# A change to a kernel

A Trainium2 kernel in Tile. Each change is traced through the code before it is run; then its result is given, and at the end why.

## The inputs

From the reference program:

~~~python
D_MODEL = 2048
BATCH = 1
SEQ = 1024
DEPTH = 1
NSA_HEADS = 16
NSA_GROUPS = 4
NSA_HEAD_DIM = 64
NSA_REP = NSA_HEADS // NSA_GROUPS
NSA_WIDTH = NSA_HEADS * NSA_HEAD_DIM
KV_WIDTH = NSA_GROUPS * NSA_HEAD_DIM
CMP_BLOCK = 32
CMP_STRIDE = 16
CMP_HIDDEN = 128
SEL_BLOCK = 64
SEL_TOPK = 8
WINDOW = 512
Q_BLOCK = 128
SSM_WIDTH = 1024
SSM_GROUP = 16
SSM_GROUPS = SSM_WIDTH // SSM_GROUP
SSM_STATE = 64
DT_MIN = 1e-3
DT_MAX = 1e-1
REL_BUCKETS = 32
REL_MAX_DIST = 128
DEEPNORM_ALPHA = (2 * DEPTH) ** 0.25
DEEPNORM_BETA = (8 * DEPTH) ** -0.25
LN_EPS = 1e-5
MASK_VALUE = -1e30
FORCE_VALUE = 1e4
IN_SPLITS = (NSA_WIDTH, 6 * KV_WIDTH, 3 * NSA_HEADS, NSA_WIDTH, SSM_WIDTH, SSM_WIDTH, D_MODEL, D_MODEL)
IN_WIDTH = sum(IN_SPLITS)
kernel_name = 'hybrid_nsa_s5_gated_block'
~~~

The reference program's inputs, by name, type and shape:

~~~text
x: float32 [1, 1024, 2048]
c: float32 [1, 2048]
w_ada: float32 [1, 2048, 6144]
b_ada: float32 [1, 6144]
w_in: float32 [1, 2048, 9776]
rel_bias: float32 [32, 16]
cmp_pos_k: float32 [1, 32, 64]
cmp_pos_v: float32 [1, 32, 64]
w_cmp_k1: float32 [1, 2048, 128]
w_cmp_k2: float32 [1, 128, 64]
w_cmp_v1: float32 [1, 2048, 128]
w_cmp_v2: float32 [1, 128, 64]
ssm_a_re: float32 [1, 64, 64]
ssm_a_im: float32 [1, 64, 64]
ssm_log_dt: float32 [1, 64]
ssm_b_re: float32 [1, 64, 64, 16]
ssm_b_im: float32 [1, 64, 64, 16]
ssm_c_re: float32 [1, 64, 16, 64]
ssm_c_im: float32 [1, 64, 16, 64]
ssm_d: float32 [1, 1024]
w_glu: float32 [1, 1024, 1024]
b_glu: float32 [1, 1024]
w_branch_nsa: float32 [1, 1024, 2048]
w_branch_ssm: float32 [1, 1024, 2048]
w_out: float32 [1, 2048, 2048]
ln_g: float32 [1, 2048]
ln_b: float32 [1, 2048]
~~~

## The kernel

This version passes the check below. Parts that the changes do not touch are left out, as marked.

~~~python
import math
from contextlib import ExitStack
import concourse.bass as bass
from concourse import mybir
F32 = mybir.dt.float32
F32R = mybir.dt.float32r
I32 = mybir.dt.int32
AF = mybir.ActivationFunctionType
ALU = mybir.AluOpType
AX = mybir.AxisListType
PSUM = bass.MemoryType.PSUM
DRAM = bass.MemoryType.DRAM
ADD, SUB, MUL, MAX, MIN = ALU.add, ALU.subtract, ALU.mult, ALU.max, ALU.min
D = 2048
T = 1024
KT = 16
H = 16
G = 4
NB = 8
ALPHA = 2.0 ** 0.25
EPS = 1e-5
NEG = 1e30
# ... lines 23 to 29 stand in the diff
def row_stats(nc, pool, st):
    V, S = nc.vector, nc.scalar
    mv = pool.tile([128, 2], F32, name="mv", tag="mv", bufs=2)
    V.bn_aggr(mv, st)
    v = pool.tile([128, 3], F32, name="rsd", tag="rsd", bufs=2)
    V.tensor_scalar(v[:, 0:1], mv[:, 1:2], EPS, None, op0=ADD)
    V.reciprocal(v[:, 1:2], v[:, 0:1])
    S.activation(v[:, 2:3], v[:, 1:2], AF.Sqrt)
    V.scalar_tensor_tensor(v[:, 1:2], v[:, 2:3], v[:, 2:3], v[:, 0:1], op0=MUL, op1=MUL)
    V.tensor_scalar(v[:, 1:2], v[:, 1:2], -0.5, 1.5, op0=MUL, op1=ADD)
    V.tensor_tensor(mv[:, 1:2], v[:, 2:3], v[:, 1:2], op=MUL)
    return mv
def _hybrid(es, tc, A, out):
    nc = tc.nc
    V, S, P, PE = nc.vector, nc.scalar, nc.gpsimd, nc.tensor
    ld, st_ = nc.sync.dma_start, nc.sync.dma_start
    rd = nc.sync.dma_start
    def f(ap):
        return ap.bitcast(F32)
    dp = es.enter_context(tc.tile_pool(name="dram", bufs=1, space=DRAM))
    def scratch(name, shape):
        return dp.tile(shape, F32, name=name)
    us_d = [scratch(f"us_d{i}", [8, 16, 8, 128]) for i in range(8)]
    y_d = [scratch(f"y_d{i}", [8, 16, 8, 128]) for i in range(8)]
    y2_d = [scratch(f"y2_d{i}", [128, T]) for i in range(8)]
    cin_d = [scratch(f"cin_d{i}", [128, 16, 64]) for i in range(4)]
    q_d = [scratch(f"q_d{i}", [64, 8, T]) for i in range(G)]
    k_d = [[scratch(f"k_d{w}_{g}", [2, 64, T]) for g in range(G)] for w in range(2)]
    v_d = [[[scratch(f"v_d{w}_{g}_{hf}", [128, 4, 128]) for hf in range(2)] for g in range(G)] for w in range(2)]
    za_d = [scratch(f"za_d{i}", [128, T]) for i in range(8)]
    zb_d = [scratch(f"zb_d{i}", [128, T]) for i in range(8)]
    ga_d = [scratch(f"ga_d{i}", [128, T]) for i in range(16)]
    gb_d = [scratch(f"gb_d{i}", [128, T]) for i in range(16)]
    gate_d = scratch("gate_d", [1, D])
    na_d = [scratch(f"na_d{i}", [128, 512]) for i in range(16)]
    m_d = [scratch(f"m_d{i}", [128, 512]) for i in range(16)]
    kcc_d = scratch("kcc_d", [128, G, 64])
    vcc_d = scratch("vcc_d", [64, G, 128])
    tz_d = [scratch(f"tz_d{g}", [4, 128, 384]) for g in range(G)]
    bf_d = scratch("bf_d", [128, 512])
# ... lines 70 to 75 stand in the diff
    ones = cst.tile([128, 128], F32, name="ones")
    V.memset(ones, 1.0)
    bada = cst.tile([128, KT, 2], F32, name="bada")
    ld(bada, A["bada"])
# ... lines 80 to 131 stand in the diff
            for i in range(2):
                V.bn_stats(st6[:, 2 * c + i], t[c][:, 512 * i:512 * i + 512])
        mv = row_stats(nc, p0, st6)
        for c in range(2):
            if c == 0:
                V.tensor_scalar(t[c], t[c], mv[:, 0:1], mv[:, 1:2], op0=SUB, op1=MUL)
            else:
                nm = p0.tile([128, 1], F32, name="nm", tag="nm", bufs=2)
# ... lines 140 to 288 stand in the diff
        ld(oh, A["onehot"][:, 384:])
# ... lines 290 to 303 stand in the diff
            for hf in range(2):
                cs = slice(512 * c + 256 * hf, 512 * c + 256 * hf + 256)
                o = gp[:, 256 * hf:256 * hf + 256]
                for u in range(4):
                    wg = stp.tile([128, 4, 256], F32, name="wg", tag="stg")
                    ld(wg, A["w_gate"][4 * u:4 * u + 4, :, cs].rearrange("k p c -> p k c"))
                    for i in range(4):
                        r = 32 * i
                        PE.matmul(o[r:r + 32], cP[:, 4 * u + i], wg[:, i], start=u == 0, stop=u == 3, tile_position=(0, r))
                    yield
            cs = slice(512 * c, 512 * c + 512)
            s = stage()
            t, b = s[:, :512], s[0:32, 512:]
            S.copy(t, gp)
            S.copy(b, gp[0:32])
            ld(b, A["b_gate"][0:1, cs].to_broadcast([32, 512]))
            g2 = bank()
            PE.matmul(g2[0:32], ones[:, 0:32], t, start=True, stop=True)
# ... lines 322 to 328 stand in the diff
    for n, w in (("ks", 0), ("kw", 1)):
        for i in range(2):
            jobs.append((TILES[n][i], ev_k, w, i))
# ... lines 332 to 387 stand in the diff
    def split(pool, src):
        hi = pool.tile([128, 512], F32R, name="op", tag="op")
        S.copy(hi, src)
        lo = pool.tile([128, 512], F32R, name="op", tag="op")
        V.tensor_tensor(lo, src, f(hi), op=SUB)
        return hi, lo
    def product(w, *sums, rp=None):
        for u in range(2):
            with tc.high_priority(offset=WPRI):
                hi, lo = w_unit(w[:, 4 * u:4 * u + 4], rp=rp)
            for ps, x in sums:
                for j in range(4):
                    k = 4 * u + j
                    PE.matmul(ps, hi[:, j], x[k][0], start=k == 0, stop=False)
                    PE.matmul(ps, hi[:, j], x[k][1], start=False, stop=False)
                    PE.matmul(ps, lo[:, j], x[k][0], start=False, stop=k == 7)
    def fetch(*srcs):
        t, c = stage(), 0
        for x in srcs:
            w = x.shape[-1]
            rd(t[:, c:c + w], x)
            c += w
        return t
    def operand(pool, srcs):
        x = []
        for hi_, lo_ in srcs:
            p = [pool.tile([128, 512], F32R, name="op", tag="op") for _ in range(2)]
            rd(f(p[0]), hi_)
            rd(f(p[1]), lo_)
            x.append(p)
        return x
    halves = [slice(0, 512), slice(512, 1024)]
    def glu(psum, pools, gp):
        x = [[], []]
        for k in range(8):
            t = fetch(y2_d[k])
            for hf in range(2):
                x[hf].append(split(pools[hf], t[:, halves[hf]]))
        for i in range(8):
            ps = [psum(), psum()]
            product(A["w_glu"][i], (ps[0], x[0]), (ps[1], x[1]))
            y2, zb = fetch(y2_d[i]), fetch(zb_d[i])
            for hf in range(2):
                t = gp.tile([128, 512], F32, name="t", tag="gt", bufs=2)
                S.activation(t, ps[hf], AF.Tanh, bias=hb[:, i:i + 1], scale=0.5)
                V.scalar_tensor_tensor(t, t, 1.0, y2[:, halves[hf]], op0=ADD, op1=MUL)
                V.tensor_tensor(t, t, zb[:, halves[hf]], op=MUL)
                hi = gp.tile([128, 512], F32R, name="hi", tag="ghi", bufs=2)
                lo = gp.tile([128, 512], F32R, name="lo", tag="glo", bufs=2)
# ... lines 437 to 455 left out
    def branch_nsa(psum, pool, hf, rp=None):
# ... lines 457 to 466 left out
    def merged(mp, srcs, load=False):
        m = []
        for t in srcs:
            hi = mp.tile([128, 512], F32R, name="m", tag="m")
            lo = mp.tile([128, 512], F32R, name="m", tag="m")
            if load:
                raw = mp.tile([128, 512], F32, name="mraw", tag="mraw", bufs=MR)
# ... lines 474 to 479 left out
    with (tc.tile_pool(name="at2", bufs=1, side="right") as ap,
          tc.tile_pool(name="opx", bufs=16, side="right") as opx, tc.tile_pool(name="aps2", bufs=1, space=PSUM) as aps):
        att = Attention(env, ap, aps, min(qb for _, qb in late), NB, dict(pw=PWB, psl=4, pt=3, s=PS_, t=PT, o=1, q=2, pc=2, k=2))
        def work():
# ... lines 484 to 488 left out
        w, n, grp = work(), 0, None
        for u, (g, qb) in enumerate(late):
            if g != grp:
                att.group(g)
                grp = g
# ... lines 494 to 496 left out
        for _ in w:
            pass
    mp = es.enter_context(tc.tile_pool(name="mp", bufs=32, side="right"))
    tl = es.enter_context(tc.tile_pool(name="tl", bufs=1, side="right"))
# ... lines 501 to 503 left out
    def out_tokens(m, hf, final, ahead=None):
        r = [tl.tile([128, D], F32, name="r", tag="r", bufs=5) for _ in range(4)]
        stt = [tl.tile([128, 4, 6], F32, name="stt", tag="stt", bufs=5) for _ in range(4)]
        def norm(b, last=False):
# ... lines 508 to 516 left out
        def times(a, mk, b, hi, lo, k):
# ... lines 518 to 520 left out
            PE.matmul(a, mk[1][:, t], hi, start=False, stop=k == KT - 1)
        kept = {}
        for c in range(4):
            cs = slice(512 * c, 512 * c + 512)
# ... lines 525 to 527 left out
            for bs in ((0, 1), (2, 3)) if split_up else (range(4),):
                acc = [psum_a() if c % 2 and b > 1 else psum_e() for b in bs]
                for k in range(KT):
                    if k in kept:
                        hi, lo = kept[k]
                    elif split_up and k >= 8:
                        raw = tl.tile([128, 512], F32, name="wraw", tag="wraw", bufs=3)
                        ld(raw, A["w_out"][k][:, cs])
                        hi, lo = kept[k] = split(opd, raw)
                    else:
                        with tc.high_priority(offset=WPRI):
                            hi, lo = w_unit(A["w_out"][k][:, cs], [128, 512], tl)
                    if split_up and k >= 8:
                        continue
                    for b, a in zip(bs, acc):
                        times(a, m[k], b, hi, lo, k)
                for b, a in zip(bs, acc):
                    for k in kept:
                        times(a, m[k], b, *kept[k], k)
                for b, a in zip(bs, acc):
                    x = fetch(A["x"][512 * hf + 128 * b:512 * hf + 128 * b + 128, cs])[:, :512]
                    V.tensor_tensor(r[b][:, cs], a, rows["gate"][:, cs], op=MUL)
# ... lines 550 to 555 left out
            for b in range(4):
                norm(b)
    n_ps = [0]
    def psum_ae():
        n_ps[0] += 1
        return psum_a() if n_ps[0] <= 2 else psum_e()
    m = [merged(mp, branch_nsa(psum_ae, opd, 1, tl))]
    rows = {n: tl.tile([128, D], F32, name=n) for n in ("ln_g", "ln_b", "gate")}
    for c in range(4):
        cs = slice(512 * c, 512 * c + 512)
        for n, t in rows.items():
# ... lines 567 to 573 stand in the diff
        return ap.bitcast(F32)
    def split(name, src, shape, bufs=1):
        hi = cp.tile(shape, F32R, name=name + "h", tag=name + "h", bufs=bufs)
        lo = cp.tile(shape, F32R, name=name + "l", tag=name + "l", bufs=bufs)
        S.copy(hi, src)
        V.tensor_tensor(lo, src, f(hi), op=SUB)
        return hi, lo
    for kind in range(2):
        n = "kv"[kind]
        raw = cp.tile([128, 8, G, 68], F32, name="craw", tag="craw")
        V.memset(raw[:, :, :, 64:68], 0.0)
        pos = cp.tile([128, 8, 2], F32, name="cpos", tag="cpos")
        ld(pos, A["pos_" + n])
        V.tensor_copy(raw[:, :, 0, 64:66], pos)
        for par in range(2):
            for g in range(G):
                rd(raw[64 * par:64 * par + 64, :, g, 0:64], cin_d[2 * kind + g // 2][64 * (g % 2):64 * (g % 2) + 64, par::2])
        t = split("ct", raw, [128, 8, G, 68])
        hid = bank()
# ... lines 593 to 599 stand in the diff
                o = hid[:, :264]
                PE.matmul(o, wh[:, j], a[0], start=i == 0, stop=False)
                PE.matmul(o, wh[:, j], a[1], start=False, stop=False)
                PE.matmul(o, wl[:, j], a[0], start=False, stop=i == 15)
        b = cp.tile([128, 1], F32, name="cb", tag="cb")
        S.copy(b, hid[:, 64:65])
        u_ = cp.tile([128, 256], F32, name="cu", tag="cu")
        V.tensor_scalar(u_.rearrange("p (g n) -> p g n", g=G), hid[:, :264].rearrange("p (g n) -> p g n", g=G)[:, :, 0:64],
                        b, None, op0=ADD)
        z = cp.tile([128, 256], F32, name="cz", tag="cz")
        V.tensor_tensor(z, u_, u_, op=MUL)
        V.tensor_scalar(z, z, 0.044715, 1.0, op0=MUL, op1=ADD)
        V.tensor_tensor(z, z, u_, op=MUL)
        S.activation(z, z, AF.Tanh, scale=math.sqrt(2 / math.pi))
        V.tensor_scalar(u_, u_, 0.5, None, op0=MUL)
        hd = cp.tile([128, G, 64], F32, name="chd", tag="chd")
        V.memset(hd, 0.0)
        V.scalar_tensor_tensor(hd[:, :, 0:NC], z.rearrange("p (g n) -> p g n", g=G)[:, :, 0:NC], 1.0,
                               u_.rearrange("p (g n) -> p g n", g=G)[:, :, 0:NC], op0=ADD, op1=MUL)
        if kind == 0:
            w2 = cp.tile([128, 128], F32, name="cw2", tag="cw2")
            ld(w2, A["w_k2"])
            w2h, w2l = split("cw2", w2, [128, 128])
            hh, hl = split("chs", hd, [128, G, 64])
            o = bank()
            ov = o[:, :256]
            hh, hl = (x.rearrange("p g n -> p (g n)") for x in (hh, hl))
            PE.matmul(ov, w2h, hh, start=True, stop=False)
            PE.matmul(ov, w2h, hl, start=False, stop=False)
            PE.matmul(ov, w2l, hh, start=False, stop=True)
            for i, x in enumerate(split("cko", ov, [128, 256])):
                rows = slice(64 * i, 64 * i + 64)
                st_(kcc_d[rows], f(x)[rows].rearrange("p (g n) -> p g n", g=G))
        else:
            w2 = cp.tile([128, 64], F32, name="cw2v", tag="cw2v")
            ld(w2, A["w_v2"])
            o = bank()
            for g in range(G):
                PE.matmul(o[0:64, 64 * g:64 * g + 64], hd[:, g], w2, start=True, stop=True)
            vo = cp.tile([64, G, 128], F32R, name="cvo")
            ov = o[0:64, :256].rearrange("p (g d) -> p g d", g=G)
            S.copy(vo[:, :, 0:64], ov)
            V.tensor_tensor(vo[:, :, 64:128], ov, f(vo[:, :, 0:64]), op=SUB)
            st_(vcc_d, f(vo))
class Attention:
    def __init__(self, env, pool, pspool, first, end, bufs):
        self.__dict__.update(env)
        self.pool, self.pspool, self.end, self.bufs = pool, pspool, end, bufs
        self.NK = 128 * end
        self.first = first
# ... lines 650 to 658 left out
    def tl(self, name, shape, dt=F32, kind=None, n=1):
        return self.pool.tile(shape, dt, name=name, tag=name, bufs=self.bufs.get(kind, n) if kind else n)
    def psum(self, tag):
        return self.pspool.tile([128, 512], F32, name="p" + tag, tag="p" + tag, bufs=self.bufs[tag])
    def group(self, g):
        V, rd, NK = self.nc.vector, self.rd, self.NK
        self.g = g
        def f(ap):
            return ap.bitcast(F32)
        if self.first == 0:
            self.window_keys(0, NK)
        self.KS = self.tl("ks", [128, NK], F32R, "k")
        rd(f(self.KS), self.k_d[0][g].rearrange("i d t -> (i d) t")[:, :NK])
        self.BN = self.tl("bn", [128, 4, 256], F32, "kv")
        t = self.tz_d[g]
        rd(self.BN, bass.AP(tensor=t.tensor, offset=t.offset + 127, ap=[[383, 128], [384 * 128, 4], [1, 256]]))
        self.VC = self.tl("vc", [64, 128], F32R, "kv")
        rd(f(self.VC), self.vcc_d[:, g])
        if self.BF is None:
            self.BF = self.tl("bf", [128, 384])
            t = self.bf_d
            rd(self.BF, bass.AP(tensor=t.tensor, offset=t.offset + 127, ap=[[511, 128], [1, 384]]))
        nb = NK // 128
        self.VS = self.tl("vs", [128, nb, 128], F32R, "kv")
        self.VW = self.tl("vw", [128, nb, 128], F32R, "kv")
        for v, t in ((self.VW, self.v_d[1][g]), (self.VS, self.v_d[0][g])):
            for hf in range(2):
                c = slice(4 * hf, min(4 * hf + 4, nb))
                rd(f(v)[:, c], t[hf][:, :c.stop - c.start])
        self.BC = self.tl("bc", [128, 4, 120 - 8 * self.first], F32, "kv")
        V.memset(self.BC[:, :, 0:48], 0.0)
        V.memset(self.BC[:, :, 63:], NEG)
        V.tensor_copy(self.BC[:, :, 48:63], self.BN[:, :, 31:256:16])
# ... lines 692 to 696 left out
    def scores(self, q, h, K, c0, total, cut):
        PE = self.nc.tensor
# ... lines 699 to 706 left out
    def unit(self, qb):
        nc, g = self.nc, self.g
        V, S, PE, P = nc.vector, nc.scalar, nc.tensor, nc.gpsimd
        rd, st_ = self.rd, self.st
        def f(ap):
            return ap.bitcast(F32)
# ... lines 713 to 715 left out
        za = self.tl("za", [128, 2, 128], F32, "q")
# ... lines 717 to 807 left out
        def flip(srcs, n):
            tp = self.psum("t")
# ... lines 810 to 833 left out
        def weigh(pr, blocks, rest=0):
            while len(blocks) > rest:
                bl = blocks[:2]
                del blocks[:2]
                hl = flip([t[h][:, 128 * i:128 * i + 128] for t, i, _ in bl for h in (2 * pr, 2 * pr + 1)], 128)
# ... lines 839 to 891 left out
        V.scalar_tensor_tensor(t, t, 0.5, za, op0=MUL, op1=MUL)
        hl = self.tl("ptl", [128, 512], F32R, "pt").rearrange("p (i r t) -> p i r t", i=2, r=2)
        hi, lo = hl[:, 0], hl[:, 1]
        S.copy(hi, t)
        V.tensor_tensor(lo, t, f(hi), op=SUB)
# ... lines 897 to 906 left out
TILES = _tiles()
class Ssm:
    def __init__(self, nc, tc, A, sc, ident, ld, rd, st_):
        self.nc, self.tc, self.A, self.sc = nc, tc, A, sc
        self.ident, self.ld, self.rd, self.st_ = ident, ld, rd, st_
    def tables(self, tp):
        nc, sc, A, ld = self.nc, self.sc, self.A, self.ld
        V, S = nc.vector, nc.scalar
        n_ = [0]
        turn = [False]
        def t():
            n_[0] += 1
            if turn[0]:
                return tp.tile([128, 32], F32, name="sst", tag="sst", bufs=20)
            return tp.tile([128, 32], F32, name=f"ss{n_[0]}")
# ... lines 922 to 925 left out
        def ts(a, s1, op0, s2=None, op1=None, o=None):
# ... lines 927 to 960 left out
        _, dt = exp(ldt)
# ... lines 962 to 981 left out
        ts(nr, 1.0, ADD, o=PW[0][:, :, 1])
        tt(mag, sn, MUL, PW[1][:, :, 1])
        lam = [[PW[i][:, :, j] for i in range(2)] for j in range(9)]
        turn[0] = True
        for j in range(2, 9):
            cmul(lam[j], lam[j // 2], lam[j - j // 2])
        turn[0] = False
# ... lines 989 to 994 left out
        rd = t()
# ... lines 996 to 1005 left out
        turn[0] = True
# ... lines 1007 to 1022 left out
    def block(self, sp, bank, b, us_d, y_d, y2_d, stage):
        nc, A, ld, rd, st_, ident = self.nc, self.A, self.ld, self.rd, self.st_, self.ident
        V, S, PE = nc.vector, nc.scalar, nc.tensor
        al = slice(4 * b, 4 * b + 4)
        def tl(tag, shape):
            return sp.tile(shape, F32, name=tag, tag=tag)
# ... lines 1029 to 1037 left out
        t1, t2 = tl("t1", [128, 4, 8, 16]), tl("t2", [128, 4, 8, 16])
        x1, x2 = tl("x1", [128, 4, 16]), tl("x2", [128, 4, 16])
# ... lines 1040 to 1050 left out
        def last(a):
# ... lines 1052 to 1055 left out
        tt(t1, mid(bb[0]), RV[0], MUL)
        tt(t2, mid(bb[1]), RV[1], MUL)
        tt(E[0], t1, t2, SUB)
        tt(t1, mid(bb[0]), RV[1], MUL)
        tt(t2, mid(bb[1]), RV[0], MUL)
        tt(E[1], t1, t2, ADD)
        W = [tl(f"v{i}", full) for i in range(2)]
        tt(t1, mid(C[0]), PW[0], MUL)
        tt(t2, mid(C[1]), PW[1], MUL)
        lo, hi = slice(0, 64), slice(64, 128)
        for h, rows in enumerate((lo, hi)):
            tt(W[h][lo], t1[rows], t2[rows], SUB)
        tt(t1, mid(C[0]), PW[1], MUL)
        tt(t2, mid(C[1]), PW[0], MUL)
        for h, rows in enumerate((lo, hi)):
            V.scalar_tensor_tensor(W[h][hi], t1[rows], -1.0, t2[rows], op0=MUL, op1=SUB)
# ... lines 1072 to 1076 left out
        kp = bank()
        ET = [tl(f"et{i}", [128, 4, 128]) for i in range(2)]
        for i in range(2):
            tp = bank()
            for a in range(4):
                PE.transpose(tp[:, 128 * a:128 * a + 128], E[i][:, a].rearrange("p s c -> p (s c)"), ident[:, :128])
            S.copy(ET[i], tp.rearrange("p (a x) -> p a x", a=4))
# ... lines 1084 to 1088 left out
        S.copy(ka[:, :112], kp[:, :112])
        V.scalar_tensor_tensor(ka[:, 112:128], self.dm, self.d[:, b:b + 1], kp[:, 112:128], op0=MUL, op1=ADD)
        Tz = tl("w4", [128, 8, 8, 16])
        for hf in range(2):
            wp = bank()
            for j in range(4):
                off = 16 * (7 - (4 * hf + j))
                PE.transpose(wp[:, 128 * j:128 * j + 128], ka[:, off:off + 128], ident[:, :128])
            S.copy(Tz[:, :, 4 * hf:4 * hf + 4], wp.rearrange("p (t g c) -> p g t c", t=4, g=8))
        X = [bank(), bank()]
        for i in range(2):
            for a in range(4):
# ... lines 1101 to 1107 stand in the diff
        for j in range(7):
            n = 1 << j
            u = [self.UP[i][:, al, j:j + 1].to_broadcast([128, 4, n]) for i in range(2)]
            a, c = slice(0, n), slice(n, 2 * n)
            tt(tv[0][:, :, a], R[0][:, :, a], u[0], MUL)
            tt(tv[1][:, :, a], R[1][:, :, a], u[1], MUL)
            tt(R[0][:, :, c], tv[0][:, :, a], tv[1][:, :, a], SUB)
            tt(tv[0][:, :, a], R[0][:, :, a], u[1], MUL)
            tt(tv[1][:, :, a], R[1][:, :, a], u[0], MUL)
            tt(R[1][:, :, c], tv[0][:, :, a], tv[1][:, :, a], ADD)
        Xv = [x.rearrange("p (a m) -> p a m", a=4) for x in X]
        Gt = [tl(f"e{i}", [128, 4, 128]) for i in range(2)]
        tt(tv[0], Xv[0], R[0], MUL)
        tt(tv[1], Xv[1], R[1], MUL)
        tt(Gt[0], tv[0], tv[1], ADD)
        tt(tv[0], Xv[1], R[0], MUL)
        tt(tv[1], Xv[0], R[1], MUL)
        tt(Gt[1], tv[0], tv[1], SUB)
        Sc = [tl(f"et{i}", [128, 4, 128]) for i in range(2)]
        for i in range(2):
            for a in range(4):
                V.tensor_tensor_scan(Sc[i][:, a], self.rho[:, 4 * b + a:4 * b + a + 1].to_broadcast([128, 128]),
                                     Gt[i][:, a], 0.0, MUL, ADD)
        Hs = [tl(f"e{i}", [128, 4, 128]) for i in range(2)]
        tt(tv[0], Sc[0], R[0], MUL)
        tt(tv[1], Sc[1], R[1], MUL)
        for h, rows in enumerate((lo, hi)):
            tt(Hs[h][lo], tv[0][rows], tv[1][rows], SUB)
        tt(tv[0], Sc[1], R[0], MUL)
        tt(tv[1], Sc[0], R[1], MUL)
        for h, rows in enumerate((lo, hi)):
            tt(Hs[h][hi], tv[0][rows], tv[1][rows], ADD)
        ysb = None
        Y = [bank(), bank()]
# ... lines 1142 to 1148 left out
        for h in range(2):
            S.copy(yp[:, :, h], Y[h].rearrange("p (a m) -> p a m", a=4))
        st_(y_d.rearrange("t c g m -> (t c) (g m)"), ysb.rearrange("p g m -> p (g m)"))
        y = tl("gy", [128, T])
# ... lines 1153 to 1155 left out
        V.tensor_scalar(z, z, 0.044715, 1.0, op0=MUL, op1=ADD)
        tt(z, z, y, MUL)
        S.activation(z, z, AF.Tanh, scale=math.sqrt(2 / math.pi))
# ... lines 1159 to 1163 left out
def _layout(inputs):
# ... lines 1165 to 1170 left out
    wa = i["w_ada"][0]
# ... lines 1172 to 1178 left out
    us = w[:, ng + 48 + 1024:ng + 48 + 2048][:, perm]
# ... lines 1180 to 1212 left out
    oh = np.zeros((32, 768), np.float32)
# ... lines 1214 to 1221 left out
    for qb in range(4, 8):
# ... lines 1223 to 1234 left out
def kernel(**inputs):
# ... lines 1236 to 1240 left out
    aps = {k[3:]: nc.dram_tensor(k, v.shape, mybir.dt.from_np(v.dtype), kind="ExternalInput").ap()
# ... lines 1242 to 1247 left out
~~~

## The check

Each version is built for the chip and then run in the instruction-level simulator with its race detector on. The run must end, and the outputs must be finite and agree with the reference within bounds. A version can fail by a data race, a semaphore race, a deadlock, NaN or inf, wrong values, a read of memory that it has not written, or a refusal by the build. The simulator fills memory that was never written with NaN and refuses most reads of bytes that still belong to an earlier tile. Tile gives a tile its slot at its first write; tiles of one tag take their slots in the order in which the code first writes them, while other ready work may be reordered; a deadlock over slots is found when the kernel is built.

## Change 1, to the kernel above

~~~diff
--- before.py
+++ after.py
@@ -23,7 +23,7 @@
 WPRI = 300
 PS_, PT, PWB, WR = 3, 2, 4, 2
 MR = 2
-EARLY = (6, 6, 6, 4)
+EARLY = (5, 5, 5, 5)
 def hybrid_kernel(tc, A, out):
     with ExitStack() as es:
         _hybrid(es, tc, A, out)
@@ -70,6 +70,9 @@
     ob_d = [[scratch(f"ob_d{hf}_{i}", [2, 128, 512]) for i in range(8)] for hf in range(2)]
     oa_d = [[scratch(f"oa_d{hf}_{g}", [2, 128, 2, 512]) for g in range(G)] for hf in range(2)]
     mb_d = [scratch(f"mb_d{i}", [128, 512]) for i in range(16)]
+    hc_d = [[scratch(f"hc_d{i}_{j}", [7, 128, 2, 512]) for j in range(4)] for i in range(2)]
+    pt_d = [scratch(f"pt_d{i}", [128, T]) for i in range(76)]
+    png_d = scratch("png_d", [128, T])
     cst = es.enter_context(tc.tile_pool(name="cst", bufs=1))
     ident = cst.tile([128, 128], F32, name="ident")
     ld(ident, A["ident"])
@@ -80,52 +83,156 @@
     mods = cst.tile([128, KT, 2], F32, name="mods")
     gts = cst.tile([128, NB, 48], F32, name="gts")
     wp = es.enter_context(tc.tile_pool(name="wp", bufs=3))
-    stp = es.enter_context(tc.tile_pool(name="st", bufs=3))
-    p1 = ExitStack()
-    xh = p1.enter_context(tc.tile_pool(name="xh", bufs=32, side="right"))
+    stp = es.enter_context(tc.tile_pool(name="st", bufs=4))
+    psa = es.enter_context(tc.tile_pool(name="psa", bufs=2, space=PSUM))
+    rawp = []
     def w_unit(src, shape=[128, 4, 128], rp=None):
-        raw = (rp or wp).tile([128, 512], F32, name="wraw", tag="wraw", bufs=3 if rp else WR)
+        raw = (rp or rawp[0]).tile([128, 512], F32, name="wraw", tag="wraw", bufs=3 if rp else WR)
         if len(shape) == 3:
             raw = raw.rearrange("p (k c) -> p k c", k=4)
         ld(raw, src)
+        return w_split(raw, shape)
+    def w_split(raw, shape=[128, 4, 128]):
         hi = wp.tile(shape, F32R, name="whi", tag="whi")
         S.copy(hi, raw)
         lo = wp.tile(shape, F32R, name="wlo", tag="wlo")
         V.tensor_tensor(lo, raw, f(hi), op=SUB)
         return hi, lo
-    hhi, hlo = [None] * KT, [None] * KT
-    w_in = A["w_in"]
-    def mm6(ps, k, hi, lo, ku):
-        a = k == 0
-        z = k == KT - 1
-        for hf in range(2):
-            c = slice(512 * hf, 512 * hf + 512)
-            PE.matmul(ps[hf], hi[:, ku], hhi[k][:, c], start=a, stop=False)
-            PE.matmul(ps[hf], hi[:, ku], hlo[k][:, c], start=False, stop=False)
-        for hf in range(2):
-            c = slice(512 * hf, 512 * hf + 512)
-            PE.matmul(ps[hf], lo[:, ku], hhi[k][:, c], start=False, stop=z)
     def stage(dt=F32):
         return stp.tile([128, T], dt, name="stg", tag="stg")
-    sc_cm = tc.tile_pool(name="sc", bufs=1)
-    sc = sc_cm.__enter__()
-    cP = sc.tile([128, KT, 32], F32, name="cP")
+    p1 = ExitStack()
+    hcp = p1.enter_context(tc.tile_pool(name="hc", bufs=28, side="right"))
+    psb = p1.enter_context(tc.tile_pool(name="psb", bufs=2, space=PSUM))
+    wk = p1.enter_context(tc.tile_pool(name="wk", bufs=3, side="right"))
+    w_in = A["w_in"]
+    turn = [0]
+    def psum_a():
+        return psa.tile([128, 512], F32, name="pa", tag="d")
+    def dbank():
+        turn[0] ^= 1
+        return (psa if turn[0] else psb).tile([128, 512], F32, name="dps", tag="d")
+    def acc():
+        return wk.tile([128, 512], F32, name="acc", tag="acc", bufs=2)
+    lh, rh = slice(0, 512), slice(512, 1024)
+    hc = {}
+    B11, B21, B22, T4, T1, T2, T3 = range(7)
+    PRODUCTS = ((B11, "a", True), (T2, "b", True), (T1, "e", True), (T3, "b", False),
+                (B22, "e", False), (B21, "a", False), (T4, "b", False))
+    def combine(x0, x1, put):
+        b11, b12, b21, b22 = x0[:, lh], x0[:, rh], x1[:, lh], x1[:, rh]
+        t1, t2 = acc(), acc()
+        P.tensor_tensor(t1, b12, b11, op=SUB)
+        P.tensor_tensor(t2, b22, t1, op=SUB)
+        P.tensor_tensor(b12, b22, b12, op=SUB)
+        for i, x in ((B11, b11), (T2, t2), (T1, t1), (T3, b12), (B22, b22), (B21, b21), (T4, t2)):
+            if i == T4:
+                P.tensor_tensor(t2, b21, t2, op=SUB)
+            d = put(i)
+            S.copy(d[:, 0], x)
+            V.tensor_tensor(d[:, 1], x, f(d[:, 0]), op=SUB)
+    def keep(j):
+        def put(i):
+            d = hcp.tile([128, 2, 512], F32R, name="hc", tag="hc")
+            hc[i, j] = d
+            return d
+        return put
+    def fetch_h(half):
+        for i, _, _ in PRODUCTS:
+            for j in range(4):
+                d = hc[i, j] = hcp.tile([128, 2, 512], F32R, name="hc", tag="hc")
+                rd(f(d), hc_d[half][j][i])
+    def weights(wis, half):
+        c = []
+        for wi in wis:
+            t = wk.tile([128, 8, 128], F32, name="wr", tag="wr")
+            ld(t, w_in[wi][:, 8 * half:8 * half + 8])
+            c.append(t)
+        a11, a12, a21, a22 = c[0][:, 0::2], c[0][:, 1::2], c[1][:, 0::2], c[1][:, 1::2]
+        s3 = wk.tile([128, 4, 128], F32, name="ws", tag="ws", bufs=1)
+        P.tensor_tensor(s3, a11, a21, op=SUB)
+        yield w_split(a11)
+        P.tensor_tensor(a11, a22, s3, op=SUB)
+        yield w_split(a11)
+        P.tensor_tensor(a21, a21, a22, op=ADD)
+        yield w_split(a21)
+        yield w_split(s3)
+        P.tensor_tensor(a11, a12, a11, op=SUB)
+        yield w_split(a11)
+        yield w_split(a12)
+        yield w_split(a22)
+    def product(ps, i, hi, lo, first):
+        for j in range(4):
+            bh, bl = hc[i, j][:, 0], hc[i, j][:, 1]
+            PE.matmul(ps, hi[:, j], bh, start=first and j == 0, stop=False, skip_group_check=True)
+            PE.matmul(ps, hi[:, j], bl, start=False, stop=False, skip_group_check=True)
+            PE.matmul(ps, lo[:, j], bh, start=False, stop=j == 3, skip_group_check=True)
+    def dense(pair, half, last):
+        wis = [p[0] for p in pair]
+        w = weights(wis, half)
+        y = [stage(), stage()]
+        if last:
+            for t, wi in zip(y, wis):
+                rd(t, pt_d[wi])
+        c11, c12, c21, c22 = y[0][:, lh], y[0][:, rh], y[1][:, lh], y[1][:, rh]
+        ps = {}
+        s1 = acc() if last else c21
+        for n, (i, b, first) in enumerate(PRODUCTS):
+            with tc.high_priority(offset=WPRI):
+                hi, lo = next(w)
+            if first:
+                ps[b] = dbank()
+            product(ps[b], i, hi, lo, first)
+            if n == 1:
+                S.copy(s1, ps["a"])
+                if last:
+                    u2 = acc()
+                    V.tensor_tensor(u2, ps["b"], s1, op=ADD)
+                    P.tensor_tensor(c12, c12, u2, op=ADD)
+                else:
+                    V.tensor_tensor(c12, ps["b"], s1, op=ADD)
+            elif n == 2:
+                if last:
+                    V.tensor_tensor(c22, ps["e"], c22, op=ADD)
+                else:
+                    S.copy(c22, ps["e"])
+            elif n == 3:
+                u3 = acc()
+                V.tensor_tensor(u3, ps["b"], s1, op=ADD)
+                P.tensor_tensor(c22, c22, u3, op=ADD)
+                if last:
+                    P.tensor_tensor(c21, c21, s1, op=ADD)
+            elif n == 4:
+                V.tensor_tensor(c12, ps["e"], c12, op=ADD)
+            elif n == 5:
+                if last:
+                    V.tensor_tensor(c11, ps["a"], c11, op=ADD)
+                else:
+                    S.copy(c11, ps["a"])
+            elif n == 6:
+                V.tensor_tensor(c21, ps["b"], c21, op=ADD)
+        for t, (wi, ev, *args) in zip(y, pair):
+            if last:
+                ev(t, *args)
+            else:
+                st_(pt_d[wi], t)
+    cp_cm = tc.tile_pool(name="cpl", bufs=1, side="right")
+    cpl = cp_cm.__enter__()
+    cP = cpl.tile([128, KT, 32], F32, name="cP")
     ld(cP, A["c"])
-    ssm = Ssm(nc, tc, A, sc, ident, ld, rd, st_)
-    sct_cm = tc.tile_pool(name="sct", bufs=1)
-    sct = sct_cm.__enter__()
+    xk_cm = tc.tile_pool(name="xk", bufs=10, side="right")
+    xk = xk_cm.__enter__()
     s0 = ExitStack()
     p0 = s0.enter_context(tc.tile_pool(name="p0", bufs=1))
-    pp = s0.enter_context(tc.tile_pool(name="pp0", bufs=1, space=PSUM))
-    NS = 3
-    units = []
-    def load_wa(n):
-        wa = (stp if n % 7 % 2 else p0).tile([128, 2, 512], F32, name="wa", tag="stg" if n % 7 % 2 else "wa", bufs=3 if n % 7 % 2 else 4)
-        ld(wa, A["w_ss"][n // 8][:, 2 * (n % 8):2 * (n % 8) + 2])
+    pp = s0.enter_context(tc.tile_pool(name="pp0", bufs=2, space=PSUM))
+    n_wa = [0]
+    def load_wa(j, n):
+        n_wa[0] += 1
+        wa = stp.tile([128, 2, 512], F32, name="wa", tag="stg")
+        ld(wa, A["w_ss"][j][:, 2 * n:2 * n + 2])
         return wa
     xn, was = [], {}
     for b in range(NB):
-        t = xh.tile([128, T], F32, name=f"xa{b}", tag="xh"), xh.tile([128, T], F32, name=f"xb{b}", tag="xh")
+        t = [hcp.tile([128, T], F32, name="xn", tag="hc") for _ in range(2)]
         st6 = p0.tile([128, 4, 6], F32, name="st6", tag="st6", bufs=2)
         for c in range(2):
             ld(t[c], A["x"][128 * b:128 * b + 128, T * c:T * c + T])
@@ -140,149 +247,117 @@
                 V.tensor_scalar(nm, mv[:, 0:1], mv[:, 1:2], -1.0, op0=MUL, op1=MUL)
                 S.activation(t[c], t[c], AF.Identity, bias=nm, scale=mv[:, 1:2])
         xn.append(t)
-        if b > 1:
-            was[b - 2] = load_wa(b - 2)
-    xs = [(p0 if k == KT - 1 else xh).tile([128, T], F32, name=f"x{k}", tag="x15" if k == KT - 1 else "xh")
-          for k in range(KT)]
+        if b > 3:
+            was[b - 4] = load_wa(0, b - 4)
+    xs = [(hcp if k < 6 else xk).tile([128, T], F32, name="x", tag="hc" if k < 6 else "xk") for k in range(KT)]
     for hf in range(2):
         for k in range(KT):
-            tp = pp.tile([128, 512], F32, name="tp", tag="st", bufs=6)
+            tp = pp.tile([128, 512], F32, name="tp", tag="tp")
             for b in range(4):
                 PE.transpose(tp[:, 128 * b:128 * b + 128], xn[4 * hf + b][k // 8][:, 128 * (k % 8):128 * (k % 8) + 128], ident[:, :128])
             S.copy(xs[k][:, 512 * hf:512 * hf + 512], tp)
-    for k in range(0, KT, 2):
-        mp = pp.tile([128, 512], F32, name="mp", tag="mp", bufs=2)
+    def modulate(j):
+        mp = pp.tile([128, 512], F32, name="mp", tag="mp")
         for n in range(8):
-            wa = was.pop(4 * k + n) if 4 * k + n in was else load_wa(4 * k + n)
+            wa = was.pop(8 * j + n) if 8 * j + n in was else load_wa(j, n)
             for i in range(2):
                 r = 32 * (2 * n % 4 + i)
                 PE.matmul(mp[r:r + 32], cP[:, 2 * n + i], wa[:, i], start=n < 2, stop=n > 5, tile_position=(0, r))
-        pm = p0.tile([128, 512], F32, name="pm", tag="pm", bufs=1)
+        pm = acc()
         S.copy(pm, mp)
+        k = 2 * j
         for i in range(4):
             PE.matmul(mp[:, i:i + 1], pm[:, 128 * i:128 * i + 128], ones[:, :1], start=True, stop=True)
         V.tensor_tensor(mods[:, k:k + 2], mp[:, :4].rearrange("p (k i) -> p k i", k=2), bada[:, k:k + 2], op=ADD)
         V.tensor_scalar(mods[:, k:k + 2, 0:1], mods[:, k:k + 2, 0:1], 1.0, None, op0=ADD)
-        if k % 4 == 0:
-            units.append([w_unit(w_in[TILES["us"][i]][:, k:k + 4]) for i in range(NS)])
-    acc = [[pp.tile([128, 512], F32, name="acc", tag="st", bufs=6) for _ in range(2)] for _ in range(NS)]
-    for k in range(KT):
-        V.tensor_scalar(xs[k], xs[k], mods[:, k, 0:1], mods[:, k, 1:2], op0=MUL, op1=ADD)
-        hhi[k] = xh.tile([128, T], F32R, name=f"hhi{k}", tag="xh")
-        S.copy(hhi[k], xs[k])
-        hlo[k] = xh.tile([128, T], F32R, name=f"hlo{k}", tag="xh")
-        V.tensor_tensor(hlo[k], xs[k], f(hhi[k]), op=SUB)
-        for i in range(NS):
-            mm6(acc[i], k, *units[k // 4][i], k % 4)
-    ssm.tables(sct)
-    def ev_us(ps, i):
-        s = stage()
-        sv_ = s.rearrange("p (s m) -> p s m", s=8)
-        for hf in range(2):
-            S.copy(sv_[:, :, 64 * hf:64 * hf + 64], ps[hf].rearrange("p (m s) -> p s m", s=8))
-        st_(us_d[i].rearrange("s c g m -> (c g) s m"), sv_)
-    for i in range(NS):
-        ev_us(acc[i], i)
-    s0.close()
-    sct_cm.__exit__(None, None, None)
-    psa = es.enter_context(tc.tile_pool(name="psa", bufs=2, space=PSUM))
-    psb = p1.enter_context(tc.tile_pool(name="psb", bufs=2, space=PSUM))
-    turn = [0]
-    def psum_a():
-        return psa.tile([128, 512], F32, name="pa", tag="d")
-    def pair():
-        turn[0] ^= 1
-        return [(psa if turn[0] else psb).tile([128, 512], F32, name="dps", tag="d") for _ in range(2)]
-    pss_cm = tc.tile_pool(name="pss", bufs=4, space=PSUM)
-    pss = pss_cm.__enter__()
-    side = iter(())
-    def dense(wi, ev, *a):
-        ps = pair()
-        for u in range(4):
-            with tc.high_priority(offset=WPRI):
-                hi, lo = w_unit(w_in[wi][:, 4 * u:4 * u + 4])
-            for ku in range(4):
-                mm6(ps, 4 * u + ku, hi, lo, ku)
-            next(side, None)
-        ev(ps, *a)
+        for k in (2 * j, 2 * j + 1):
+            V.tensor_scalar(xs[k], xs[k], mods[:, k, 0:1], mods[:, k, 1:2], op0=MUL, op1=ADD)
+    for j in range(4):
+        modulate(j)
+        combine(xs[2 * j], xs[2 * j + 1], keep(j))
     def bank():
         return pss.tile([128, 512], F32, name="sps", tag="s")
-    def ev_cin(ps, i):
+    def ev_us(y, i):
+        s = stage()
+        S.copy(s.rearrange("p (s m) -> p s m", s=8), y.rearrange("p (m s) -> p s m", s=8))
+        st_(us_d[i].rearrange("s c g m -> (c g) s m"), s.rearrange("p (s m) -> p s m", s=8))
+    def ev_cin(y, i):
         s = stage()
         v = s.rearrange("p (b m) -> p b m", b=16)
-        for hf in range(2):
-            S.copy(v[:, :, 32 * hf:32 * hf + 32], ps[hf].rearrange("p (m b) -> p b m", b=16))
+        S.copy(v, y.rearrange("p (m b) -> p b m", b=16))
         st_(cin_d[i], v)
-    def ev_split(ps, scale):
-        hi, lo = stage(F32R), stage(F32R)
-        for hf in range(2):
-            c = slice(512 * hf, 512 * hf + 512)
-            S.mul(hi[:, c], ps[hf], scale)
-            V.scalar_tensor_tensor(lo[:, c], ps[hf], scale, f(hi[:, c]), op0=MUL, op1=SUB)
-        return f(hi), f(lo)
-    def ev_q(ps, i):
-        hi, lo = ev_split(ps, -0.125)
+    def ev_split(y, scale):
+        hi = stage(F32R)
+        S.mul(hi, y, scale)
+        lo = y.bitcast(F32R)
+        V.scalar_tensor_tensor(lo, y, scale, f(hi), op0=MUL, op1=SUB)
+        return f(hi), y
+    def ev_q(y, i):
+        hi, lo = ev_split(y, -0.125)
         for j in range(2):
             h = 2 * i + j
             st_(q_d[h // 4][:, h % 4], hi[64 * j:64 * j + 64])
             st_(q_d[h // 4][:, 4 + h % 4], lo[64 * j:64 * j + 64])
-    def ev_k(ps, w, i):
-        hi, lo = ev_split(ps, 1.0)
+    def ev_k(y, w, i):
+        hi, lo = ev_split(y, 1.0)
         for j in range(2):
             st_(k_d[w][2 * i + j][0], hi[64 * j:64 * j + 64])
             st_(k_d[w][2 * i + j][1], lo[64 * j:64 * j + 64])
-    def ev_v(ps, w, i):
-        s = stage()
-        for hf in range(2):
-            S.copy(s[:, 512 * hf:512 * hf + 512], ps[hf])
+    def ev_v(y, w, i):
         for hf in range(2):
             tp = bank()
             for b in range(4):
-                PE.transpose(tp[:, 128 * b:128 * b + 128], s[:, 512 * hf + 128 * b:512 * hf + 128 * b + 128], ident[:, :128])
+                PE.transpose(tp[:, 128 * b:128 * b + 128], y[:, 512 * hf + 128 * b:512 * hf + 128 * b + 128], ident[:, :128])
             vt = stp.tile([128, 2, 4, 128], F32R, name="vt", tag="stg")
             tv = tp.rearrange("p (b g d) -> p g b d", b=4, g=2)
             S.copy(vt[:, :, :, 0:64], tv)
             V.tensor_tensor(vt[:, :, :, 64:128], tv, f(vt[:, :, :, 0:64]), op=SUB)
             for j in range(2):
                 st_(v_d[w][2 * i + j][hf], f(vt[:, j]))
-    def ev_silu2(ps, dst):
+    def ev_silu2(y, dst):
         s = stage()
-        for hf in range(2):
-            c = slice(512 * hf, 512 * hf + 512)
-            S.activation(s[:, c], ps[hf], AF.Tanh, scale=0.5)
-            V.scalar_tensor_tensor(s[:, c], s[:, c], 1.0, ps[hf], op0=ADD, op1=MUL)
-        st_(dst, s)
-    def ev_tanh(ps, dst):
+        S.activation(s, y, AF.Tanh, scale=0.5)
+        V.scalar_tensor_tensor(y, s, 1.0, y, op0=ADD, op1=MUL)
+        st_(dst, y)
+    def ev_tanh(y, dst):
+        S.activation(y, y, AF.Tanh, scale=0.5)
+        st_(dst, y)
+    def dense_ng(half, last):
+        raw = wk.tile([128, 8, 64], F32, name="wng", tag="wr")
+        ld(raw, A["w_ng"][:, 8 * half:8 * half + 8])
+        hl = []
+        for i in range(2):
+            t = wp.tile([128, 4, 128], F32R, name="whl", tag="whi")
+            S.copy(t[:, :, 0:64], raw[:, i::2])
+            V.tensor_tensor(t[:, :, 64:128], raw[:, i::2], f(t[:, :, 0:64]), op=SUB)
+            hl.append(t)
         s = stage()
-        for hf in range(2):
-            S.activation(s[:, 512 * hf:512 * hf + 512], ps[hf], AF.Tanh, scale=0.5)
-        st_(dst, s)
-    def dense_ng():
-        ps = pair()
-        for u in range(4):
-            raw = wp.tile([128, 4, 64], F32, name="wng", tag="wraw", bufs=WR)
-            ld(raw, A["w_ng"][:, 4 * u:4 * u + 4])
-            hl = wp.tile([128, 4, 128], F32R, name="whl", tag="whi")
-            S.copy(hl[:, :, 0:64], raw)
-            V.tensor_tensor(hl[:, :, 64:128], raw, f(hl[:, :, 0:64]), op=SUB)
-            for ku in range(4):
-                k = 4 * u + ku
-                for hf in range(2):
-                    c = slice(512 * hf, 512 * hf + 512)
-                    PE.matmul(ps[hf], hl[:, ku], hhi[k][:, c], start=k == 0, stop=False)
-                    PE.matmul(ps[hf], hl[:, ku], hlo[k][:, c], start=False, stop=k == KT - 1)
-        s = stage()
+        if last:
+            rd(s, png_d)
+        for c, ops in ((lh, ((0, B11), (1, B21))), (rh, ((0, B11), (0, T1), (1, B22)))):
+            ps = dbank()
+            n = 0
+            for i, x in ops:
+                for j in range(4):
+                    for part in range(2):
+                        n += 1
+                        PE.matmul(ps, hl[i][:, j], hc[x, j][:, part], start=n == 1, stop=n == 8 * len(ops))
+            if last:
+                V.tensor_tensor(s[:, c], ps, s[:, c], op=ADD)
+            else:
+                S.copy(s[:, c], ps)
+        if not last:
+            st_(png_d, s)
+            return
         low = stp.tile([64, T], F32, name="low", tag="stg")
-        for hf in range(2):
-            c = slice(512 * hf, 512 * hf + 512)
-            S.copy(low[:, c], ps[hf][64:128])
-            V.tensor_tensor(s[0:64, c], ps[hf][0:64], low[:, c], op=ADD)
+        S.copy(low, s[64:128])
+        V.tensor_tensor(s[0:64], s[0:64], low, op=ADD)
         tp = bank()
         for b in range(NB):
             PE.transpose(tp[:, 64 * b:64 * b + 64], s[0:64, 128 * b:128 * b + 128], ident[0:64, 0:64])
         S.activation(gts, tp.rearrange("p (b c) -> p b c", b=NB)[:, :, 0:48], AF.Tanh, scale=0.5)
         V.tensor_scalar(gts, gts, 0.5, 0.5, op0=MUL, op1=ADD)
-    with tc.tile_pool(name="t5", bufs=1) as t5:
+    def t5_steps(t5):
         rb = t5.tile([32, H], F32, name="rb")
         ld(rb, A["rel_bias"])
         oh = t5.tile([32, 384], F32, name="oh")
@@ -290,14 +365,16 @@
         mk = t5.tile([128, 768], F32, name="mk")
         ld(mk, A["dist_mask"][0:1, :].to_broadcast([128, 768]))
         st_(bf_d, mk[:, :512])
-        rbx = t5.tile([32, H, 128], F32, name="rbx")
-        V.tensor_copy(rbx, rb.unsqueeze(2).to_broadcast([32, H, 128]))
         for h in range(H):
+            rbx = t5.tile([32, 128], F32, name="rbx", tag="rbx", bufs=2)
+            V.tensor_copy(rbx, rb[:, h:h + 1].to_broadcast([32, 128]))
             tp = bank()
-            PE.matmul(tp[:, :384], rbx[:, h], oh, start=True, stop=True)
+            PE.matmul(tp[:, :384], rbx, oh, start=True, stop=True)
             ln = t5.tile([128, 384], F32, name="ln", tag="ln", bufs=2)
             V.tensor_tensor(ln, tp[:, :384], mk[:, 384:], op=ADD)
             st_(tz_d[h // 4][h % 4], ln)
+            if h % 4 == 3:
+                yield
     def gate_steps():
         for c in range(4):
             gp = bank()
@@ -322,7 +399,7 @@
             V.tensor_tensor(b, b, g2[0:32], op=ADD)
             st_(gate_d[:, cs], b[0:1])
     jobs = []
-    for i in range(NS, 8):
+    for i in range(8):
         jobs.append((TILES["us"][i], ev_us, i))
     for n, i in (("kc", 0), ("kc", 1), ("vc", 2), ("vc", 3)):
         jobs.append((TILES[n][i % 2], ev_cin, i))
@@ -332,56 +409,101 @@
     for n, w in (("vs", 0), ("vw", 1)):
         for i in range(2):
             jobs.append((TILES[n][i], ev_v, w, i))
-    n_group = []
-    for i in range(0, 8, 2):
-        for j in (i, i + 1):
-            jobs.append((TILES["q"][j], ev_q, j))
-        for j in (i, i + 1):
-            jobs.append((TILES["za"][j], ev_silu2, za_d[j]))
-        n_group.append(len(jobs))
+    for i in range(8):
+        jobs.append((TILES["q"][i], ev_q, i))
+    for i in range(8):
+        jobs.append((TILES["za"][i], ev_silu2, za_d[i]))
+    n_one = len(jobs) // 2
     for i in range(16):
         jobs.append((TILES["ga"][i], ev_tanh, ga_d[i]))
     for i in range(16):
         jobs.append((TILES["gb"][i], ev_tanh, gb_d[i]))
     for i in range(8):
         jobs.append((TILES["zb"][i], ev_silu2, zb_d[i]))
+    pairs = [jobs[i:i + 2] for i in range(0, len(jobs), 2)]
+    one, two = pairs[:n_one], pairs[n_one:]
+    for n in range(4):
+        dense(one[n], 0, False)
+        modulate(4 + n)
+    s0.close()
+    pss_cm = tc.tile_pool(name="pss", bufs=4, space=PSUM)
+    pss = pss_cm.__enter__()
+    def put_off(j):
+        def put(i):
+            d = stage(F32R).rearrange("p (i t) -> p i t", i=2)
+            late.append((hc_d[1][j][i], d))
+            return d
+        return put
+    gate = gate_steps()
+    for n in range(4, n_one):
+        dense(one[n], 0, False)
+        j = n - 4
+        if j < 4:
+            late = []
+            combine(xs[8 + 2 * j], xs[9 + 2 * j], put_off(j))
+        elif j < 8:
+            for i in range(7):
+                st_(hc_d[0][j - 4][i], f(hc[i, j - 4]))
+        if j == 3:
+            xk_cm.__exit__(None, None, None)
+        if j >= 4:
+            for _ in range(3):
+                next(gate, None)
+    dense_ng(0, False)
+    with tc.tile_pool(name="t5", bufs=1) as t5:
+        for _ in t5_steps(t5):
+            pass
+    with tc.high_priority(offset=WPRI):
+        fetch_h(1)
+    sc_cm = tc.tile_pool(name="sc", bufs=1)
+    sc = sc_cm.__enter__()
+    ssm = Ssm(nc, tc, A, sc, ident, ld, rd, st_)
+    with tc.tile_pool(name="sct", bufs=1) as sct:
+        ssm.tables(sct)
     sp_cm = tc.tile_pool(name="sp", bufs=1)
     sp = sp_cm.__enter__()
-    side = gate_steps()
-    n = 0
-    for b in range(8):
-        for _ in range(3 if b == 0 else 2):
-            dense(*jobs[n])
-            n += 1
-        ssm.block(sp, bank, b, us_d[b], y_d[b], y2_d[b], stage)
-    for _ in side:
+    for n in range(n_one):
+        dense(one[n], 1, True)
+        if n % 2:
+            b = n // 2
+            if b < 8:
+                ssm.block(sp, bank, b, us_d[b], y_d[b], y2_d[b], stage)
+        next(gate, None)
+    for _ in gate:
         pass
+    cp_cm.__exit__(None, None, None)
+    dense_ng(1, True)
     sp_cm.__exit__(None, None, None)
     sc_cm.__exit__(None, None, None)
-    while n < n_group[0]:
-        dense(*jobs[n])
-        n += 1
     with tc.tile_pool(name="cp", bufs=1) as cp:
-        compress(nc, cp, A, bank, cin_d, kcc_d, vcc_d, ld, rd, st_)
-    dense_ng()
+        compress(nc, cp, A, bank, cin_d, kcc_d, vcc_d, ld, rd, st_, w_split)
     pss_cm.__exit__(None, None, None)
     env = dict(nc=nc, A=A, ld=ld, rd=rd, st=st_, ident=ident, gts=gts, k_d=k_d, v_d=v_d, kcc_d=kcc_d,
                vcc_d=vcc_d, q_d=q_d, za_d=za_d, tz_d=tz_d, bf_d=bf_d, oa_d=oa_d)
     late = [(g, qb) for g in range(G) for qb in range(EARLY[g], NB)]
     with tc.tile_pool(name="at", bufs=1) as ap, tc.tile_pool(name="aps", bufs=1, space=PSUM) as aps:
         att = Attention(env, ap, aps, 0, max(EARLY), dict(pw=2, psl=2, pt=2, s=2, t=1, o=1))
-        for g in range(G):
-            while n < n_group[g]:
-                dense(*jobs[n])
+        work = [(p, 1, False) for p in two]
+        work += [None] + [(p, 0, True) for p in two]
+        early = [(g, qb) for g in range(G) for qb in range(EARLY[g])]
+        n, grp = 0, None
+        def step():
+            if work[n] is None:
+                with tc.high_priority(offset=WPRI):
+                    fetch_h(0)
+            else:
+                dense(*work[n])
+        for u, (g, qb) in enumerate(early):
+            if g != grp:
+                att.group(g)
+                grp = g
+            att.unit(qb)
+            while n < (u + 1) * len(work) // len(early):
+                step()
                 n += 1
-            att.group(g)
-            for qb in range(EARLY[g]):
-                att.unit(qb)
     opd = es.enter_context(tc.tile_pool(name="opd", bufs=16))
-    while n < len(jobs):
-        dense(*jobs[n])
-        n += 1
     p1.close()
+    rawp.append(es.enter_context(tc.tile_pool(name="rawp", bufs=WR)))
     hb = cst.tile([128, 8], F32, name="hb")
     ld(hb, A["b_glu"])
     V.tensor_scalar(hb, hb, 0.5, None, op0=MUL)
@@ -567,7 +689,7 @@
             rd(t[:, cs], (gate_d if n == "gate" else A[n])[0:1, cs].to_broadcast([128, 512]))
     out_tokens(m[0], 1, False, lambda: m.append(merged(mp, m_d, True)))
     out_tokens(m[1], 0, True)
-def compress(nc, cp, A, bank, cin_d, kcc_d, vcc_d, ld, rd, st_):
+def compress(nc, cp, A, bank, cin_d, kcc_d, vcc_d, ld, rd, st_, w_split):
     V, S, PE = nc.vector, nc.scalar, nc.tensor
     NC = 63
     def f(ap):
@@ -593,7 +715,7 @@
         for u in range(4):
             w = cp.tile([128, 4, 128], F32, name="cw1", tag="cw1", bufs=2)
             ld(w, A[f"w_{n}1"][:, 4 * u:4 * u + 4])
-            wh, wl = split("cw", w, [128, 4, 128], 2)
+            wh, wl = w_split(w)
             for j in range(4):
                 i = 4 * u + j
                 a = [x[:, i % 8, :, i // 8:i // 8 + 66] for x in t]
@@ -1101,7 +1223,8 @@
                 for h in range(2):
                     PE.matmul(X[i][64 * h:64 * h + 64, 128 * a:128 * a + 128], ET[i][:, a, 64 * h:64 * h + 64],
                               U[:, 2 * a + h], start=True, stop=True)
-        R = [tl(f"rot{i}", [128, 4, 128]) for i in range(2)]
+        rot = tl("gy", [128, 2, 4, 128])
+        R = [rot[:, i] for i in range(2)]
         V.memset(R[0][:, :, 0:1], 1.0)
         V.memset(R[1][:, :, 0:1], 0.0)
         tv = [t.rearrange("p a s c -> p a (s c)") for t in (t1, t2)]
~~~

### Trace

1. Hunks in the diff's order.
 - `EARLY` becomes (5,5,5,5).
 - New DRAM tiles `hc_d[2][4]`, `pt_d[76]`, `png_d`.
 - `stp` goes to 4 slots. PSUM pools `psa`, `psb` open early. New right-side pools `hcp` (28 slots), `wk`, `cpl`, `xk`.
 - `w_unit` is split into `w_unit` and `w_split`. `combine`, `weights`, `product` and `dense` form a seven-product scheme on block pairs, one K half at a time.
 - Setup: `xn` and `xs` live in tag `hc` or `xk`, and `modulate(j)` replaces the loop over k.
 - The `ev_*` functions take an SBUF tile, and `dense_ng` works per half.
 - The T5 table becomes a generator with a small `rbx`.
 - The job loop gains `put_off`, `fetch_h`, stores of partials, and a rearranged pool order.
 - `compress` takes `w_split`.
 - `rot` moves to tag `gy`.

2. PSUM banks. At setup `psa` holds 2, `psb` 2, and `pp0` has tags `tp` and `mp` with 2 each, which makes 8. After `s0.close()`, `pss` takes the 4 released. After `pss` closes, `aps` takes s=2, t=1, o=1, which is 4. Every stage totals 8, so the banks fit.

3. Do the seven products give the right block product?
 - Weights: `s3` = A11−A21. The second yield is A22−s3 = A21+A22−A11 = S2. The third is S1 = A21+A22, the fourth s3, the fifth A12−S2 = S4, the sixth A12, the seventh A22.
 - Inputs: t1 = B12−B11, t2 = B22−t1, `b12` becomes B22−B12, and the last `t2` is B21−T2.
 - Output: n=1 gives c12 = P1+P6. n=2 gives c22 = P5. n=3 gives c22 += P1+P6+P7. n=4 adds P5+P3 to c12. n=5 gives c11 = P1+P2. n=6 adds P6+P7+A22(B21−T2) to c21, which holds P1.
 - All four agree with the Winograd form. With `last`, each starts from the loaded partial, and c21 gains `s1` at n=3.

4. Do accumulations that resume after `stop` keep their sums? Bank "b" starts at n=1, j=0 and resumes at n=3 and n=6 with start=False. The Trainium skill's PSUM page says that a matmul without the first flag adds where the bit is set, that the last flag has no effect, and that, transposes of 1- or 2-byte elements apart, only a first flag over that bank and quadrant clears bits. Each of a, b, e owns a bank of its own, so nothing clears them midway. The read of `ps["b"]` at n=1 precedes the n=3 write as a tracked dependency. The sums hold.

5. Slots of `acc`, 2 deep. With `last`, `s1` and `u2` are live at n=1. `u2` ends at the Pool add into c12, and `u3` at n=3 takes its slot, while `s1` ends at the c21 add. In `combine`, t1 and t2 take both after `pm` has been read. No cycle appears.

6. Slots of `hc`, 28 deep. `xn` uses 16 and `xs[0..5]` uses 6. `keep(0)` fills the 6 free plus one of the 16 that the transposes release. `keep(1)` and `keep(2)` bring the count to 21, and only 22 are available until `xs` ends. `keep(3)` takes the 22nd, then slots of `xs[0..5]`, read for the last time by combines 0 to 2. `xk` has 10 slots for k=6..15. This closes.

7. Engine operands. Pool operations in `combine`, `weights` and the c12/c22/c21 updates name only SBUF tiles. Vector operations that read PSUM take one PSUM input. `ev_split` writes `lo` over `y` at equal addresses and after `hi` has read it. All are legal.

8. Pool order. On the right, `hcp`, `wk`, `cpl`, `xk` close as `xk`, then `cpl`, then `p1`. On the left, `p0`, `t5`, `sc`/`sct`, `sp`, `cp`, `at` nest. At setup the right side has 112+18+2+40 = 172 KiB, and the left has 12+16 KiB plus `cst` and small `p0` tiles. `cst` is partly unprinted, so that total cannot be finished. The visible part stays under 208 KiB. Likewise `sp` and `at` totals rest on unprinted lines.

9. `rot` in tag `gy`: [128,2,4,128] is 4 KiB, equal to `y`'s [128,T]. The last read of R is the `Hs` product, written in the code before `y = tl("gy", ...)`, so the slot passes in order.

10. Who writes the new DRAM tiles?
 - `pt_d[wi]`: `st_(pt_d[wi], t)` with last False, read by `rd(t, pt_d[wi])` with last True. Group one runs (0, False) then (1, True); group two runs (1, False) then (0, True). Every index is stored first.
 - `png_d`: `dense_ng(0, False)` stores, `dense_ng(1, True)` reads. Closed.
 - `hc_d[0]`: for j=4..7, `st_(hc_d[0][j - 4][i], f(hc[i, j - 4]))` stores 7 tiles each, 28 in all, before `fetch_h(1)` rebinds `hc`. `fetch_h(0)` reads them later. Closed.
 - `hc_d[1]`: read by `rd(f(d), hc_d[half][j][i])` in `fetch_h(1)`. What stores to it?

11. Tracing `put_off`, first trip n=4, j=0: `late = []`, then `combine(xs[8], xs[9], put_off(0))`. Each `put(i)` makes a stage tile, runs `late.append((hc_d[1][j][i], d))` and returns `d`. `combine` issues `S.copy(d[:, 0], x)` and `V.tensor_tensor(d[:, 1], ...)`, both into SBUF. The append issues no instruction. After `combine`, the body goes to `if j == 3` and the gate branch, and no `st_` walks `late`. On the middle trip j=1, `late = []` discards the seven entries. On the last, j=3, seven more remain in the list, and the hunk continues to `dense_ng(0, False)`, T5 and `fetch_h(1)` with no use of it. Further on `late = [(g, qb) ...]` rebinds the name. Could `combine` itself store? Its printed body has no DMA.

12. So none of the 28 slices of `hc_d[1]` is written, under that name or another, before `fetch_h(1)` reads all 28. This holds on every schedule, since a dependency cannot order a read behind a missing store. The bytes are what the simulator fills with NaN, and they would feed every `dense(one[n], 1, True)` matmul.

13. Weighing. The arithmetic, banks, slots and operand rules close. Space in `sp` and `at` is open on unprinted lines and gives no shown fault. The certain fault is the missing DRAM store of the second half of the operands. It is expected to be met at the first `fetch_h(1)` load, as a read of a tile with no writer. NaN in the results is the alternative label if that load is let through.

Verdict before the run: it reads memory that it has not written, or goes out of bounds (chance of passing: 3 in 100).

### Result

The version produced NaN or inf.

~~~text
NonfiniteError: hc_d1_0_245 has 131072 nan elements, 100%
~~~

## Trying a fix

Steps 10 to 12 found it. The message's `hc_d1_0_245` is `hc_d[1][0]`, and its 131072 NaN elements are one slice of 128 x 2 x 512, as `fetch_h(1)` reads it. The repair must store every piece that `put_off` stages; `combine` can do so right after writing it.

~~~diff
--- before.py
+++ after.py
@@ -119,5 +119,5 @@
     PRODUCTS = ((B11, "a", True), (T2, "b", True), (T1, "e", True), (T3, "b", False),
                 (B22, "e", False), (B21, "a", False), (T4, "b", False))
-    def combine(x0, x1, put):
+    def combine(x0, x1, put, off=None):
         b11, b12, b21, b22 = x0[:, lh], x0[:, rh], x1[:, lh], x1[:, rh]
         t1, t2 = acc(), acc()
@@ -131,4 +131,6 @@
             S.copy(d[:, 0], x)
             V.tensor_tensor(d[:, 1], x, f(d[:, 0]), op=SUB)
+            if off is not None:
+                st_(off[i], f(d))
     def keep(j):
         def put(i):
@@ -432,5 +434,4 @@
         def put(i):
             d = stage(F32R).rearrange("p (i t) -> p i t", i=2)
-            late.append((hc_d[1][j][i], d))
             return d
         return put
@@ -440,6 +441,5 @@
         j = n - 4
         if j < 4:
-            late = []
-            combine(xs[8 + 2 * j], xs[9 + 2 * j], put_off(j))
+            combine(xs[8 + 2 * j], xs[9 + 2 * j], put_off(j), hc_d[1][j])
         elif j < 8:
             for i in range(7):
~~~

Four calls of `combine` now store seven slices each, so all 28 slices of `hc_d[1]` have a writer before `fetch_h(1)`. Each store is written before the next piece takes a slot, so seven pieces pass through the four `stg` slots without a cycle, and no tile is added. The risk is a later fault that the NaN hid, in the second half, the attention interleaving or the unprinted lines. Chance of passing: 77 in 100.

The patched version passed the check.

The run confirms that storing each piece clears the NaN, and that the rest of change 1 agrees with the reference in the simulator; the patched version was not run on a chip. The patch cures the fault: the second half now reaches `hc_d[1]` before `fetch_h(1)` loads it. It gives up just the unused `late` list. The later fault that the forecast feared did not appear, and the printed code shows no other place to mend, since `hc_d[0]` has its own stores.

## Why change 1 failed

The rule that decides the case comes from the code: a slice of DRAM scratch that a later pass loads needs a DMA that stores it first. Writing an SBUF tile and keeping its destination in a Python list moves no data.

Before the change these lines needed no such store. The kernel split each `xs[k]` into `hhi[k]` and `hlo[k]`, which stayed in SBUF for all sixteen k, and the matmuls read them there. The change keeps one K half at a time, so the other half must pass through DRAM.

A chip would be harmed too: `dense(one[n], 1, True)` would multiply whatever the DRAM held.

The trace in hindsight. Steps 10 to 12 decided it. Step 13 expected first "a read of a tile with no writer"; the check reported the NaN contents of that same read, its stated alternative. Step 8 is false in "`cst` is partly unprinted": its tiles up to setup are all printed, 512 + 512 + 128 + 128 + 1536 = 2816 bytes. With 172 + 28 KiB and about 384 bytes of `p0`, the sum is near 203.1 KiB, under 208. The patched version leaves the pools as they were, so its pass settles the space in `sp` and `at`, which step 8 left on unprinted lines, and the product scheme for this simulator.

To carry over. When a change spills computed tiles to DRAM for a later pass, find for each reloaded slice the DMA that stores it; a Python list of (destination, tile) pairs stores nothing until some line walks it and issues the transfers.
